# A change to a kernel

A Trainium2 kernel in raw Bass. Each change is traced through the code before it is run; then its result is given, and at the end why.

## The inputs

From the reference program:

~~~python
D_MODEL = 1024
BATCH = 1
SEQ = 1024
DEPTH = 1
N_META = 16
DN_HEAD_DIM = 128
DN_HEADS = D_MODEL // DN_HEAD_DIM
DN_KEY_DIM = DN_HEADS * DN_HEAD_DIM
DN_VAL_DIM = DN_HEADS * DN_HEAD_DIM
QKV_DIM = 2 * DN_KEY_DIM + DN_VAL_DIM
DN_CONV = 4
CHUNK = 64
LEAD_PAD = (-N_META) % CHUNK
POOL_GROUPS = 4
POOL_WINDOWS = (2, 4, 8, 16)
POOL_GROUP_DIM = D_MODEL // 8
POOL_WIDTH = POOL_GROUPS * POOL_GROUP_DIM
POOL_OUT_GROUP = D_MODEL // POOL_GROUPS
N_BRANCHES = 2
SPLIT_SIZES = (QKV_DIM, DN_VAL_DIM, DN_HEADS, DN_HEADS, POOL_WIDTH, N_BRANCHES * D_MODEL)
IN_DIM = QKV_DIM + DN_VAL_DIM + 2 * DN_HEADS + POOL_WIDTH + N_BRANCHES * D_MODEL
D_FF = 256 * ((8 * D_MODEL // 3 + 255) // 256)
FFN_CONV = 3
NORM_EPS = 1e-6
kernel_name = 'hybrid_gdn_pool_meta_block'
_drawn_inputs = setup_inputs
def setup_inputs(seed: int = 0) -> dict:
    key = jax.random.key(seed)
    ks = jax.random.split(key, 16)
    f32 = jnp.float32
    def normal(k, shape, scale):
        return jax.random.normal(k, shape, f32) * scale
    x = normal(ks[0], (BATCH, SEQ, D_MODEL), 1.0)
    meta_tokens = normal(ks[1], (N_META, D_MODEL), 1.0)
    norm_mix = 1.0 + normal(ks[2], (DEPTH, D_MODEL), 0.02)
    w_in = normal(ks[3], (DEPTH, D_MODEL, IN_DIM), D_MODEL ** -0.5)
    conv_qkv = normal(ks[4], (DEPTH, DN_CONV, QKV_DIM), DN_CONV ** -0.5)
    a_log = jnp.log(jax.random.uniform(ks[5], (DEPTH, DN_HEADS), f32, 1.0, 16.0))
    dt = jnp.exp(jax.random.uniform(ks[6], (DEPTH, DN_HEADS), f32, math.log(1e-3), math.log(1e-1)))
    dt_bias = dt + jnp.log(-jnp.expm1(-dt))
    head_norm = 1.0 + normal(ks[7], (DEPTH, DN_HEAD_DIM), 0.02)
    w_pool = normal(ks[8], (DEPTH, POOL_GROUPS, POOL_GROUP_DIM, POOL_OUT_GROUP), POOL_GROUP_DIM ** -0.5)
    pool_scale = 1.0 + normal(ks[9], (DEPTH, D_MODEL), 0.02)
    w_out = normal(ks[10], (DEPTH, D_MODEL, D_MODEL), D_MODEL ** -0.5)
    norm_ffn = 1.0 + normal(ks[11], (DEPTH, D_MODEL), 0.02)
    w_up = normal(ks[12], (DEPTH, D_MODEL, 2 * D_FF), D_MODEL ** -0.5)
    conv_ffn = normal(ks[13], (DEPTH, FFN_CONV, 2 * D_FF), FFN_CONV ** -0.5)
    w_down = normal(ks[14], (DEPTH, D_FF, D_MODEL), D_FF ** -0.5)
    norm_final = 1.0 + normal(ks[15], (D_MODEL,), 0.02)
    return {'x': x, 'meta_tokens': meta_tokens, 'norm_mix': norm_mix, 'w_in': w_in,
            'conv_qkv': conv_qkv, 'a_log': a_log, 'dt_bias': dt_bias, 'head_norm': head_norm,
            'w_pool': w_pool, 'pool_scale': pool_scale, 'w_out': w_out, 'norm_ffn': norm_ffn,
            'w_up': w_up, 'conv_ffn': conv_ffn, 'w_down': w_down, 'norm_final': norm_final}
def setup_inputs(seed=0):
    import zlib
    import numpy as np
    out = dict(_drawn_inputs(seed))
    spreads = {}
    factors = {'norm_mix': 3.842,
     'head_norm': 27.535,
     'pool_scale': 22.164,
     'norm_ffn': 15.14,
     'norm_final': 8.173}
    for name, (base, spread) in spreads.items():
        noise = np.random.default_rng([zlib.crc32(name.encode()), seed]).standard_normal(out[name].shape)
        drawn = base * np.exp(spread * noise) if base else spread * noise
        out[name] = __import__('jax').numpy.asarray(drawn.astype(out[name].dtype))
    for name, factor in factors.items():
        out[name] = (out[name] * factor).astype(out[name].dtype)
    return out
~~~

## The kernel

This version passes the check below. Parts that the changes do not touch are left out, as marked.

~~~python
from contextlib import ExitStack
import numpy as np
import concourse.bass as bass
from concourse import mybir
F32 = mybir.dt.float32
F32R = mybir.dt.float32r
ACT = mybir.ActivationFunctionType
ALU = mybir.AluOpType
AX_X = mybir.AxisListType.X
P = 128
D = 1024
SEQ = 1024
META = 16
KT = D // P
T = META + SEQ
# ... lines 16 to 22 left out
OFF = META - HALO
QKV_TILES = 3 * HEADS
DFF = 2816
FT = DFF // P
# ... lines 27 to 31 left out
AB_COL = Z_COL + D
POOL_COL = AB_COL + 2 * HEADS
GA_COL = POOL_COL + 4 * P
GB_COL = GA_COL + D
# ... lines 36 to 51 left out
OUT_TILES = [0, 1, 2, 3, 4, 5, 0, 1, 2, 6, 7]
W_UP0 = W_OUT + len(OUT_TILES)
W_FFN = W_UP0 + 4
FFN_ITERS = FT // 2
# ... lines 56 to 61 stand in the diff
U_WPOOL = [U_POOL + 9, U_POOL + 12] + [U_POOL + 18 + 3 * j for j in range(6)]
U_ZG = U_POOL + 36
YB_SLOTS = 4
U_OUT = U_ZG + 6 * HEADS
# ... lines 66 to 68 left out
R_CONV, R_PSC, R_HN, R_CF = 0, 96, 104, 105
def constants():
# ... lines 71 to 76 left out
    for g, w in enumerate(WINDOWS):
# ... lines 78 to 86 left out
LAST_Y = DOUBLING[-1]
TOP_X = DOUBLING[-2]
HALF = CH // 2
SQ = CH // 4
# ... lines 91 to 96 stand in the diff
assert sum(FILLS.values()) == 9 * len(PIECES) and FILLS[STEPS[0]] < len(PIECES)
POOL_PLAN = [("tile", 2, (1, 2)), ("pool", 0), ("pool", 1), ("tile", 3, (0,)), ("KK",), ("tile", 3, (1, 2)),
             ("pool", 2), ("pool", 3), ("QK",)] + [("pool", j) for j in range(4, KT)]
OUT_PLAN = [("unit", 0, 0), ("unit", 1, 0), ("OT",), ("unit", 2, 0)] + [("unit", n, b) for b in range(3) for n in (3, 4, 5)]
OUT_PLAN += [("unit", n, b) for n, b in ((0, 1), (0, 2), (1, 1), (1, 2), (6, 0), (7, 0))]
OUT_PLAN += [("unit", 2, 1), ("back", 0), ("unit", 6, 1), ("back", 1), ("forth", 0)]
for _j, _unit in enumerate([("unit", 7, 1), ("unit", 2, 2), ("unit", 6, 2), ("unit", 7, 2), ("up", 0, 0),
# ... lines 104 to 118 left out
FIRST_TOKENS = [-(-(o + w - META) // P) for o, w in BLOCKS]
# ... lines 120 to 125 left out
def hybrid_block(nc, x, meta_tokens, norm_mix, w_in, conv_qkv, a_log, dt_bias, head_norm, w_pool,
                 pool_scale, w_out, norm_ffn, w_up, conv_ffn, w_down, norm_final, consts, out):
    with ExitStack() as ctx:
        def sem(name):
            return ctx.enter_context(nc.semaphore(name))
# ... lines 131 to 143 left out
        w_raw = at("w_raw", [P, SLOTS, D], F32)
        w_hi = at("w_hi", [P, SLOTS, D], F32R)
        w_lo = at("w_lo", [P, SLOTS, D], F32R)
# ... lines 147 to 150 left out
        tiny = at("tiny", [P, 64], F32)
        eps_t = tiny[:, 0:1]
        nss = tiny[:, 8:24]
        oss = tiny[:, 24:32]
        orr = tiny[:, 32:40]
        hdp = tiny[0:16, 40:44]
        gcur = tiny[:, 48:56]
# ... lines 158 to 188 left out
        xt, xs, gmix, prow = plan([
            ("xt", [P, 3, D], F32), ("xs", [P, 2, D], F32), ("gmix", [P, D], F32), ("prow", [P, 3, P], F32)], end[0])
# ... lines 191 to 200 left out
        wp_hi, wp_lo = plan([("wp_hi", [P, D], F32R), ("wp_lo", [P, D], F32R)], last_set + 4 * HEADS * P)
# ... lines 202 to 207 left out
        (h2,) = plan([("h2", [P, KT, D], F32)])
        xg, xv, cg, cv, sg = plan([
            ("xg", [P, TO], F32), ("xv", [P, TO], F32), ("cg", [P, SEQ], F32), ("cv", [P, SEQ], F32),
            ("sg", [P, SEQ], F32)], last_set)
        gffn = sg
        mlp_end = end[0]
        hx, h2m = plan([("hx", [P, 2, D], F32), ("h2m", [HALO, D], F32)], mlp_end)
        (fing,) = plan([("fing", [P, D], F32)], mlp_end)
        a_hi, a_lo, fino = plan([
            ("a_hi", [P, 2, SEQ], F32R), ("a_lo", [P, 2, SEQ], F32R), ("fino", [P, OUT_SLOTS, D], F32)],
            last_set - 4 * KT * TO)
        gb = ctx.enter_context(nc.psum_tensor("gb", [P, 3, 512], F32))
        db = ctx.enter_context(nc.psum_tensor("db", [P, 4, 512], F32))
        mb = ctx.enter_context(nc.psum_tensor("mb", [P, 512], F32))
# ... lines 222 to 224 left out
        yb_d = nc.dram_tensor("yb_d", [D, TO], F32, kind="Internal").ap()
        za_d = nc.dram_tensor("za_d", [D, TO], F32, kind="Internal").ap()
        yg_d = nc.dram_tensor("yg_d", [D, TO], F32, kind="Internal").ap()
        blk_d = nc.dram_tensor("blk_d", [HEADS * P, SQ], F32, kind="Internal").ap()
        sol_d = nc.dram_tensor("sol_d", [HEADS * P, SQ], F32, kind="Internal").ap()
        ot_d = nc.dram_tensor("ot_d", [D, PAD + T], F32, kind="Internal").ap()
        ident = cst[:, C_ID:C_ID + P]
        def square(p):
            return slice(SQ * p, SQ * (p + 1))
        def over_heads(m, n=HEADS):
            return m.unsqueeze(1).broadcast_to([P, n, P])
        def per_head(f, n=HEADS):
            return f.unsqueeze(2).broadcast_to([P, n, P])
# ... lines 238 to 242 left out
        s_zero = sem("s_zero")
        s_prow = sem("s_prow")
        s_hd = sem("s_hd")
        s_prmT = sem("s_prmT")
        s_prm = sem("s_prm")
        s_x = [sem(f"s_x{i}") for i in range(3)]
        s_nsq = sem("s_nsq")
# ... lines 250 to 255 stand in the diff
        s_whi = sem("s_whi")
        s_wlo = sem("s_wlo")
        s_g = sem("s_g")
        s_gfree = sem("s_gfree")
# ... lines 260 to 341 left out
        s_dnfree = sem("s_dnfree")
        s_fg = sem("s_fg")
        s_fsq = sem("s_fsq")
        s_fin = sem("s_fin")
        s_out = [sem(f"s_out{i}") for i in range(OUT_SLOTS)]
        def gain(row, n=KT):
# ... lines 348 to 354 left out
        def dbank(name, h):
            return db[:, 2 * (STEPS.index(name) % 2) + h, :].rearrange("p (m c) -> p m c", m=HEADS // 2)
        def side(m):
            return slice(m % 2 * HALF, m % 2 * HALF + HALF)
# ... lines 359 to 365 stand in the diff
        @block.sync
        def _(sp):
            def load_w(n, src, i=0, per=3, wide=False):
                if n >= SLOTS:
                    sp.wait_ge(s_wlo, n - SLOTS + 1 + per * i)
                dst = w_raw[:, n % SLOTS, :]
                if not wide:
                    dst = dst.rearrange("p (k c) -> p k c", k=KT)
                sp.dma_start(dst, src).then_inc(s_w[n % SLOTS], 16)
# ... lines 375 to 383 stand in the diff
            for j in range(3, KT + 1):
                sp.wait_ge(s_xs, j - 2)
                sp.dma_start(xt[:, j % 3, :], x[0, (j - 1) * P:j * P, :]).then_inc(s_x[j % 3], 16)
                if j in (4, 6):
# ... lines 388 to 393 left out
            for q, g in enumerate(GROUPS):
# ... lines 395 to 408 left out
            def load_row(dst, r, c, done):
                sp.dma_start(dst[:, :, :], rows_d[bass.ds(c * HEADS, HEADS), r, :].unsqueeze(0).broadcast_to([P, HEADS, P])
# ... lines 411 to 436 left out
            for j, c0 in enumerate((Z_COL, GA_COL)):
                load_w(W_ZG + j, cols(w_in, c0))
            sp.wait_ge(s_zero, 4)
# ... lines 440 to 461 left out
            for slot in range(YB_SLOTS):
                sp.wait_ge(s_yb[slot], 16 * KT // YB_SLOTS)
            sp.dma_start(yl[:, :], yb_d[0:P, :]).then_inc(s_yl, 16)
            def chunk_loads(n, last):
# ... lines 466 to 469 left out
                if not last:
# ... lines 471 to 477 left out
            with sp.Fori(0, HEADS - 1) as i:
                blocks_out(i + 1)
                for j, c0 in enumerate((Z_COL, GA_COL, GB_COL)):
# ... lines 481 to 527 left out
            sp.dma_start(gffn[:, :], norm_ffn.broadcast_to([P, D])).then_inc(s_gffn, 16)
            sp.dma_start(h2m[:, :], meta_tokens[OFF:META, :]).then_inc(s_h2x[0], 16)
            for g, (t0, t1) in enumerate(((0, 2), (2, 5), (5, KT))):
                sp.dma_start(h2[:, t0:t1, :], x[0, t0 * P:t1 * P, :].rearrange("(t p) d -> p t d", p=P)
# ... lines 532 to 538 left out
            with sp.Fori(0, FFN_ITERS - 1) as i:
                for j in range(6):
                    if j in (2, 3):
                        load_w(W_FFN + j, w_down[0, bass.ds(2 * P * i + (j - 2) * P, P), :], i, 6, wide=True)
                    else:
                        jj = j if j < 2 else j - 2
                        load_w(W_FFN + j, cols(w_up, up_cols(jj) + 2 * P + 2 * P * i), i, 6)
            for k in range(2):
# ... lines 547 to 562 stand in the diff
            pool.memset(ab_g[:, :], 0.0).then_inc(s_zero, 1)
            pool.wait_ge(s_zero, 2)
            with nc.allow_non_contiguous_dma(reason="sixteen words"):
                pool.dma_start(hdp[8:16, 0:1], dt_bias.rearrange("o h -> h o")).then_inc(s_hd, 16)
                pool.dma_start(hdp[8:16, 1:2], a_log.rearrange("o h -> h o")).then_inc(s_hd, 16)
# ... lines 568 to 583 left out
            pool.memset(pb[:, 0:16], 0.0).then_inc(s_zero, 1)
# ... lines 585 to 602 left out
            def substitute(c):
# ... lines 604 to 607 left out
                pool.drain()
                pool.memset(sol[0:n, ::SUB + 1], 1.0)
                pool.drain()
                pool.wait_ge(s_blk, 32 * c + 32)
                for j in range(SUB - 1):
                    rest = SUB - 1 - j
                    out = upd[0:n, 0:rest * (j + 1)].rearrange("p (r c) -> p r c", c=j + 1)
                    pool.tensor_tensor(out, low[:, j, j + 1:].unsqueeze(2).broadcast_to([n, rest, j + 1]),
                                       inv[:, j, 0:j + 1].unsqueeze(1).broadcast_to([n, rest, j + 1]), ALU.mult)
                    pool.drain()
                    t = pool.tensor_tensor(inv[:, j + 1:, 0:j + 1], inv[:, j + 1:, 0:j + 1], out, ALU.subtract)
                    if j < SUB - 2:
                        pool.drain()
                t.then_inc(s_sol, 1)
            pool.wait_ge(s_spill, 16 * 2 * HEADS)
            pool.memset(bds[:, :, :], 0.0).then_inc(s_zero, 1)
# ... lines 624 to 633 left out
            pool.memset(rr[:, :, :], 0.0).then_inc(s_zero, 1)
            pool.wait_ge(s_tk, 16)
            for slot in range(2):
                pool.wait_ge(s_yb[slot], 16 * KT // YB_SLOTS)
# ... lines 638 to 641 left out
            def chunk(i, last):
                substitute(i + 1)
                if not last:
# ... lines 645 to 661 left out
            with pool.Fori(0, FFN_ITERS - 1) as i:
# ... lines 663 to 667 left out
        def _(pe):
            def w_ready(n, i=0, per=3):
                pe.wait_ge(s_wlo, n + 1 + per * i)
            def unit(n, bank, o, w, k0=0, k1=KT):
                for k in range(k0, k1):
                    w1, w2 = (v[:, n % SLOTS, k * P:(k + 1) * P] for v in (w_hi, w_lo))
                    u1, u2 = (v[:, k, o:o + w] for v in (u_hi, u_lo))
                    for m, (wt, u) in enumerate(((w1, u1), (w1, u2), (w2, u1))):
                        mm = pe.matmul(gb[:, bank, 0:w], wt, u, start=(k == 0 and m == 0),
                                       stop=(k == KT - 1 and m == 2))
                return mm
            def turn_tokens(j):
                pe.wait_ge(s_xs, j + 1)
                n = META if j == 0 else P
                for h in range(2):
                    if j >= 2:
                        pe.wait_ge(s_u, 2 * (j - 2) + h + 1)
                    for k in range(4 * h, 4 * h + 4):
# ... lines 686 to 691 stand in the diff
            later = list(range(FIRST_TOKENS[0] + 1, KT + 1))
            for b, (o, w) in enumerate(BLOCKS):
                for n in range(3):
                    q = 3 * b + n
# ... lines 696 to 698 left out
                    for hf in range(2):
                        if later:
                            turn_tokens(later.pop(0))
                        if n == 0 and hf == 0:
                            pe.wait_ge(s_u, 2 * (FIRST_TOKENS[b] + 1))
                        mm = unit(W_AB + n, n, o, w, 4 * hf, 4 * hf + 4)
                    mm.then_inc(s_g, 1)
                if b == 0:
                    pe.wait_ge(s_prow, 16 * 5)
                    for r, n in enumerate((R_CF, 88, 44)):
                        t = pe.transpose(mb[:, r * P:r * P + n], prow[0:n, r, :], cst[0:n, C_ID:C_ID + n])
# ... lines 710 to 716 left out
            def turn(n, first=False):
# ... lines 718 to 720 left out
                for r, (c0, c1) in enumerate(((0, 4), (4, 8), (8, NCH))):
                    for c in range(c0, c1):
                        t = pe.transpose(db[:, r, (c - c0) * P:(c - c0 + 1) * P], sl[:, c * P:(c + 1) * P], ident)
# ... lines 724 to 735 left out
            for c in range(NCH):
                for m, src in enumerate((ab_beta, ab_g)):
                    t = pe.transpose(mb[:, (m * NCH + c) * 16:(m * NCH + c + 1) * 16],
# ... lines 739 to 743 left out
            pe.matmul(mb[:, 288:288 + NCH * HEADS], cst[:, C_CUM:C_CUM + P], gtok[:, :], start=True, stop=True)
            pe.matmul(mb[:, 360:360 + NCH * HEADS], cst[:, C_CUM + P - 1:C_CUM + P].broadcast_to([P, P]),
# ... lines 746 to 749 left out
            for r, kind in enumerate((GCUM, FKB)):
                t = pe.transpose(mb[0:NCH * HEADS, r * P:(r + 1) * P], gflat(kind), ident)
            t.then_inc(s_rowT, 1)
            def project_pool(q):
# ... lines 754 to 756 left out
                ws = slice(g * 2 * P + (j % 2) * P, g * 2 * P + (j % 2 + 1) * P)
                w1, w2 = (v[:, ws] for v in (wp_hi, wp_lo))
                for b, (o, w) in enumerate(OBLOCKS):
                    pe.wait_ge(s_gfree, U_WPOOL[j] - 3 + b + 1)
                    u1, u2 = (v[:, q // 2 % 2, OFF + o:OFF + o + w] for v in (p_hi, p_lo))
                    for m, (wt, u) in enumerate(((w1, u1), (w1, u2), (w2, u1))):
                        mm = pe.matmul(gb[:, b, 0:w], wt, u, start=(m == 0), stop=(m == 2))
# ... lines 764 to 766 left out
            def step(name, c, freed):
                bank = 2 * (STEPS.index(name) % 2)
                def each(inputs, op, tiles=False):
                    for h in range(2):
# ... lines 771 to 776 left out
                        for m in range(4):
                            t = op(db[:, bank + h, m * P:(m + 1) * P], 4 * h + m)
                        t.then_inc(s_ps[name], 1)
                def squares(inputs, op):
                    for h in range(2):
# ... lines 782 to 786 left out
                        for m in range(4 * h, 4 * h + 4):
                            t = op(db[:, bank, m * SQ:(m + 1) * SQ], m)
# ... lines 789 to 886 left out
            def chunk(i):
                for k, name in enumerate(STEPS):
# ... lines 889 to 904 left out
            def back(j):
                n, c0 = (HALO, 0) if j == 0 else (P, HALO + (j - 1) * P)
                for h in range(2):
                    if j >= 1:
                        pe.wait_ge(s_h2, 2 * (j - 1) + h + 1)
                    for k in range(4):
                        t = pe.transpose(db[0:n, h, k * P:(k + 1) * P], ht[:, 4 * h + k, c0:c0 + n], ident)
                    t.then_inc(s_h2T, 1)
            def forth(j):
                n = HALO if j == 0 else P
                pe.wait_ge(s_hx, j + 1)
                for h in range(2):
                    if j >= 1:
                        pe.wait_ge(s_u2, 2 * (j - 1) + h + 1)
                    for k in range(4 * h, 4 * h + 4):
                        t = pe.transpose(db[:, 2 + h, k % 4 * P:k % 4 * P + n], hx[0:n, j % 2, k * P:(k + 1) * P],
# ... lines 921 to 923 left out
            for kind, *tile in OUT_PLAN:
                if kind == "unit":
# ... lines 926 to 930 left out
                    for hf in range(2):
                        if (n, b) in FIRST_OF_BLOCK:
                            pe.wait_ge(s_y, 2 * b + hf + 1)
                        mm = unit(k, q % 3, o, w, 4 * hf, 4 * hf + 4)
# ... lines 935 to 954 left out
            def up(n, before, i=0):
                w_ready(n, i, 6)
                for b, (o, w) in enumerate(OBLOCKS):
                    pe.wait_ge(s_gfree, before + b - 2 + 12 * i)
                    unit(n, b, o, w).then_inc(s_g, 1)
            def down_part(n, u, q):
                t, half = divmod(u, 2)
                a1, a2 = (v[:, q, t * P:(t + 1) * P] for v in (a_hi, a_lo))
                w1, w2 = (v[:, (n + q) % SLOTS, half * 512:(half + 1) * 512] for v in (w_hi, w_lo))
                for m, (a, wt) in enumerate(((a1, w1), (a1, w2), (a2, w1))):
                    mm = pe.matmul(down_bank(u, n == W_LAST), a, wt, start=(q == 0 and m == 0), stop=(q == 1 and m == 2))
                return mm
            def down(n, i):
# ... lines 968 to 975 stand in the diff
                up(W_UP0 + j, U_UP0 + 3 * j)
            with pe.Fori(0, FFN_ITERS - 1) as i:
                up(W_FFN, U_FFN, i)
                up(W_FFN + 1, U_FFN + 3, i)
# ... lines 980 to 982 left out
                pe.wait_ge(s_dnfree, 16 * i + 2 * KT)
            w_ready(W_LAST + 1)
            pe.wait_ge(s_alo, FT - 1)
            for u in range(KT):
                if u == 4:
                    pe.wait_ge(s_gfree, U_FFN + 12 * (FFN_ITERS - 1))
                down_part(W_LAST, u, 0)
            for u in range(2 * KT):
                if u % KT == 0:
                    pe.wait_ge(s_alo, FT + u // KT)
                if u >= KT:
                    pe.wait_ge(s_dnfree, 16 * (FFN_ITERS - 1) + u - KT + 1)
# ... lines 995 to 997 left out
        def _(act):
            def w_high(n, i=0, per=3):
                act.wait_ge(s_w[n % SLOTS], 16 * (n // SLOTS + 1) + 16 * (per // 3) * i)
                act.activation(wp_hi[:, :] if n == W_WPOOL else w_hi[:, n % SLOTS, :], w_raw[:, n % SLOTS, :],
                               ACT.Copy).then_inc(s_whi, 1)
            def root(j, n, src, junk, done):
                act.activation(junk, src, ACT.Square, accum_out=nss[0:n, j:j + 1])
                act.drain()
                act.activation(nss[0:n, j:j + 1], nss[0:n, j:j + 1], ACT.Sqrt, bias=eps_t[0:n, :],
                               scale=1.0 / D).then_inc(done, 1)
            def norm_root(j):
                n = META if j == 0 else P
# ... lines 1010 to 1012 left out
                root(j, n, xt[0:n, j % 3, :], xs[0:n, j % 2, :], s_nsq)
            def ab_taken(b):
                o, w = BLOCKS[b]
                act.wait_ge(s_g, 3 * b + 1)
                act.activation(ab_beta[:, PAD + o:PAD + o + w], gb[0:16, 0, 0:w], ACT.Copy)
                act.activation(ab_t[:, PAD + o:PAD + o + w], gb[0:16, 0, 0:w], ACT.Identity,
                               bias=hdp[:, 0:1]).then_inc(s_gfree, 1)
            def qkv_taken(n, b):
                o, w = BLOCKS[b]
                act.wait_ge(s_g, 3 * b + n + 2)
                act.activation(xb[:, n, 3 + o:3 + o + w], gb[:, n + 1, 0:w], ACT.Copy).then_inc(s_gfree, 1)
            act.wait_ge(s_zero, 1)
            act.activation(tiny[:, 56:57], eps_t, ACT.Sqrt)
            norm_root(0)
# ... lines 1027 to 1032 stand in the diff
                    act.activation(u_hi[:, 4 * h:4 * h + 4, c0:c0 + n], tbank(2 * (j % 2) + h, n),
                                   ACT.Copy).then_inc(s_uhi, 1)
                if j in (2, 3, 5):
                    w_high(W_AB + (2, 3, 5).index(j))
                elif j == 6:
                    act.wait_ge(s_hd, 32)
                    act.wait_ge(s_zero, 3)
                    ab_taken(0)
            for b in range(3):
# ... lines 1042 to 1049 left out
                if b == 0:
                    act.wait_ge(s_prmT, 1)
                    for r, (p0, m) in enumerate(((0, R_CF), (R_CF, 88), (R_CF + 88, 44))):
                        act.activation(prm[:, p0:p0 + m], mb[:, r * P:r * P + m], ACT.Copy).then_inc(s_prm, 1)
            def beta_sigmoid():
                act.activation(ab_beta[:, PAD:], ab_beta[:, PAD:], ACT.Sigmoid)
            def softplus_parts():
                act.activation(ab_g[:, PAD:], ab_t[:, PAD:], ACT.Abs)
                act.activation(hdp[:, 2:3], hdp[:, 1:2], ACT.Exp)
                act.drain()
                act.activation(ab_g[:, PAD:], ab_g[:, PAD:], ACT.Exp, scale=-1.0)
                act.activation(ab_t[:, PAD:], ab_t[:, PAD:], ACT.Relu)
            def softplus_log():
                act.activation(ab_g[:, PAD:], ab_g[:, PAD:], ACT.Ln, bias=1.0).then_inc(s_na, 1)
# ... lines 1064 to 1069 left out
            def by_tokens(n, kind):
# ... lines 1071 to 1077 left out
                for r, (c0, c1) in enumerate(((0, 4), (4, 8), (8, NCH))):
                    act.wait_ge(s_tmps, 3 * n + r + 1)
                    if kind != "v":
                        q = act.activation(sq[:, c0:c1, :].rearrange("p c d -> p (c d)"), db[:, r, 0:(c1 - c0) * P],
                                           ACT.Square)
                    if kind != "q":
                        t = act.activation(tm[:, c0:c1, :].rearrange("p c d -> p (c d)"), db[:, r, 0:(c1 - c0) * P],
                                           ACT.Copy)
                if kind != "v":
                    q.then_inc(s_sq, 1)
                if kind == "q":
                    t = act.activation(tiny[:, 57:58], tiny[:, 57:58], ACT.Copy)
# ... lines 1090 to 1094 left out
            def qkv_tile(j, i=0, kind="q"):
# ... lines 1096 to 1099 left out
                for b, (o, w) in enumerate(BLOCKS):
# ... lines 1101 to 1103 left out
                    act.activation(xb[:, j % 3, 3 + o:3 + o + w], gb[:, b, 0:w], ACT.Copy).then_inc(s_gfree, 1)
# ... lines 1105 to 1108 left out
            for b, (o, w) in enumerate(BLOCKS):
                act.wait_ge(s_g, U_QKV + 6 + b + 1)
                act.activation(xb[:, 2, 3 + o:3 + o + w], gb[:, b, 0:w], ACT.Copy).then_inc(s_gfree, 1)
# ... lines 1112 to 1127 left out
            def exponentials():
                act.wait_ge(s_gsb, 1)
                act.activation(gtmp[:, 2, :], gtmp[:, 0, :], ACT.Exp)
                act.activation(gflat(EGT), mb[:, 360:360 + NCH * HEADS], ACT.Exp)
                act.wait_ge(s_ssq, 2 * HEADS)
                act.activation(gtmp[:, 1, :].rearrange("p (h c) -> p h c", h=HEADS), ssq[:, HEADS:2 * HEADS, :], ACT.Ln,
                               bias=eps_t)
                act.drain()
                act.activation(ssq[:, 0:2 * HEADS, :], ssq[:, 0:2 * HEADS, :], ACT.Sqrt, bias=eps_t).then_inc(s_exp, 1)
# ... lines 1137 to 1140 left out
            def scale_pool(j):
                tile = 2 * GROUPS[j // 2] + j % 2
                slot = j % YB_SLOTS
                if j >= YB_SLOTS:
                    act.wait_ge(s_yb[slot], 16 * (j // YB_SLOTS))
                for b, (o, w) in enumerate(OBLOCKS):
                    act.wait_ge(s_g, U_WPOOL[j] + b + 1)
                    act.activation(ybs[:, slot, o:o + w], gb[:, b, 0:w], ACT.Copy,
                                   scale=gain(R_PSC + tile, 1)).then_inc(s_gfree, 1)
                act.wait_ge(s_gfree, U_WPOOL[j] + 3)
                act.dma_start(yb_d[tile * P:(tile + 1) * P, :], ybs[:, slot, :]).then_inc(s_yb[slot], 16)
            for q, group in enumerate(GROUPS):
# ... lines 1153 to 1155 left out
                for b, (o, w) in enumerate(BLOCKS):
# ... lines 1157 to 1159 left out
                    act.activation(px[:, 16 + o:16 + o + w], gb[:, b, 0:w], ACT.Copy).then_inc(s_gfree, 1)
# ... lines 1161 to 1166 left out
                elif q == 1:
                    act.wait_ge(s_rowT, 1)
                    act.activation(rowsb[:, :, :].rearrange("p r t -> p (r t)"), mb[0:NCH * HEADS, 0:2 * P],
                                   ACT.Copy).then_inc(s_rowc, 1)
# ... lines 1171 to 1181 left out
                act.activation(p_hi[:, q % 2, :], pool_out(group)[:, 16:], ACT.Copy).then_inc(s_phi, 1)
# ... lines 1183 to 1188 left out
            for slot in range(YB_SLOTS):
                act.wait_ge(s_yb[slot], 16 * KT // YB_SLOTS)
            def copy_halves(name, dst, c):
                for h in range(2):
                    act.wait_ge(s_ps[name], 2 * c + h + 1)
                    act.activation(heads(dst, h), dbank(name, h), ACT.Copy).then_inc(s_ev[name], 1)
            def act_step(name, c, last=False):
                if name == "Y1" and not last:
                    decays(c + 1)
                elif name == "Y0":
                    act.wait_ge(s_ps["V"], 2 * c)
                    act.wait_ge(s_tt, c)
                    for p in range(2):
                        act.activation(tth[square(p), :, square(p)], tts[square(p), :, :], ACT.Copy)
                    for p in range(P // SQ):
                        t = act.activation(rr[square(p), :, square(p)], rrs[square(p), :, :], ACT.Copy)
# ... lines 1205 to 1207 left out
                elif name == "O":
                    for h in range(2):
                        act.wait_ge(s_ps[name], 2 * c + h + 1)
                        act.activation(heads(ots, h), dbank(name, h), ACT.Square).then_inc(s_osq, 1)
                        act.activation(heads(orx, h), dbank(name, h), ACT.Copy).then_inc(s_ev[name], 1)
                elif name == "SU":
                    act.wait_ge(s_oss, c + 1)
                    act.activation(orr, oss, ACT.Sqrt, bias=eps_t, scale=1.0 / P).then_inc(s_ort, 1)
# ... lines 1216 to 1220 left out
            def gates(u, i):
                t, b = divmod(u, 3)
                o, w = OBLOCKS[b]
                if t == 0:
                    act.wait_ge(s_z, 3 * i + b + 1)
                    act.activation(zs[:, o:o + w], gb[:, b, 0:w], ACT.Sigmoid).then_inc(s_zsig, 1)
                else:
# ... lines 1228 to 1233 left out
                    act.activation(gs[:, o:o + w], gb[:, b, 0:w], ACT.Sigmoid).then_inc(s_gfree, 1)
# ... lines 1235 to 1239 left out
            def chunk(i, last):
                for name in STEPS:
                    act_step(name, i if name in REC else i + 1, last)
# ... lines 1243 to 1249 left out
            def y_high(b):
                o, w = OBLOCKS[b]
                for hf in range(2):
                    ks = slice(4 * hf, 4 * hf + 4)
                    act.wait_ge(s_y1, 2 * b + hf + 1)
                    act.activation(u_hi[:, ks, o:o + w], yo[b % 2][:, ks, :], ACT.Copy).then_inc(s_yhi, 1)
            def high2(j):
                n, c0 = (HALO, 0) if j == 0 else (P, HALO + (j - 1) * P)
                for h in range(2):
                    act.wait_ge(s_hnt, 2 * j + h + 1)
                    act.activation(u_hi[:, 4 * h:4 * h + 4, c0:c0 + n], tbank(2 + h, n), ACT.Copy).then_inc(s_u2hi, 1)
            def root2(j):
# ... lines 1262 to 1265 left out
                root(j, n, h2m[:, :] if j == 0 else h2[:, j - 1, :], hx[0:n, j % 2, :], s_h2sq)
# ... lines 1267 to 1272 left out
            for kind, *tile in OUT_PLAN:
                if kind == "OT":
                    act_step("OT", NCH - 1)
                elif kind == "unit":
# ... lines 1277 to 1281 left out
                    act.activation(ht[:, n, o:o + w], gb[:, q % 3, 0:w], ACT.Copy).then_inc(s_gfree, 1)
# ... lines 1283 to 1285 left out
                elif kind == "up":
# ... lines 1287 to 1289 left out
                    act.activation((xg, xv)[n][:, o:o + w], gb[:, q % 3, 0:w], ACT.Copy).then_inc(s_gfree, 1)
# ... lines 1291 to 1298 left out
            def take(j, before, i=0):
                dst = xg if j % 2 == 0 else xv
                for b, (o, w) in enumerate(OBLOCKS):
                    act.wait_ge(s_g, before + b + 1 + 12 * i)
                    act.activation(dst[:, o:o + w], gb[:, b, 0:w], ACT.Copy).then_inc(s_gfree, 1)
            def gate(p):
# ... lines 1305 to 1307 left out
                act.activation(sg[:, :], cg[:, :], ACT.Silu).then_inc(s_sg, 1)
            def high(p, q, turns=None):
# ... lines 1310 to 1312 left out
                act.activation(a_hi[:, q, :], cv[:, :], ACT.Copy).then_inc(s_ahi, 1)
# ... lines 1314 to 1326 left out
            with act.Fori(0, FFN_ITERS - 1) as i:
# ... lines 1328 to 1344 left out
                act.wait_ge(s_cv, 2 * i + 3)
                take(1, U_FFN + 9, i)
            gate(FT - 1)
            for hf in range(2):
# ... lines 1349 to 1357 stand in the diff
                dve.drain()
            def scale(j):
                n = META if j == 0 else P
# ... lines 1361 to 1371 stand in the diff
                for h in range(2):
                    dve.wait_ge(s_uhi, 2 * j + h + 1)
                    dst = slice(4 * h, 4 * h + 4), slice(c0, c0 + n)
                    dve.tensor_tensor(u_lo[:, dst[0], dst[1]], tbank(2 * (j % 2) + h, n),
# ... lines 1376 to 1378 left out
            def conv(n, slot, taken=None):
# ... lines 1380 to 1384 left out
                dve.tensor_scalar(cacc[:, :], xb[:, slot, 3:3 + T], tap(taps - 1), None, ALU.mult)
                for j in range(taps - 2, -1, -1):
                    drain()
                    t = dve.scalar_tensor_tensor(cacc[:, :], xb[:, slot, j:j + T], tap(j), cacc[:, :],
# ... lines 1389 to 1394 left out
            dve.wait_ge(s_zero, 3)
# ... lines 1396 to 1407 left out
            drain()
            dve.tensor_scalar(ab_g[:, PAD:], ab_g[:, PAD:], hdp[:, 2:3], -1.0, ALU.mult, ALU.mult).then_inc(s_ab, 1)
            conv(QKV_TILES - 1, (QKV_TILES - 1) % 3)
            def by_chunk(m):
                return mb[:, m * NCH * 16:(m + 1) * NCH * 16].rearrange("p (c k) -> p c k", k=16)
            def cumulate():
# ... lines 1414 to 1417 left out
                dve.tensor_copy(gflat(GCUM), mb[:, 288:288 + NCH * HEADS])
                drain()
                dve.tensor_tensor(gtmp[:, 0, :], mb[:, 360:360 + NCH * HEADS], gflat(GCUM), ALU.subtract).then_inc(s_gsb, 1)
            def factors():
                dve.wait_ge(s_exp, 1)
                dve.reciprocal(ssq[:, 0:2 * HEADS, :], ssq[:, 0:2 * HEADS, :])
                drain()
# ... lines 1425 to 1431 left out
                drain()
                dve.tensor_tensor(fac[:, FQ2], fac[:, FQ], fac[:, FQ], ALU.mult)
                dve.scalar_tensor_tensor(fac[:, GLN], lk, 0.5, fac[:, GCUM], ALU.mult, ALU.add).then_inc(s_fac, 1)
                drain()
# ... lines 1436 to 1453 left out
            def dsquares(name):
                return db[:, 2 * (STEPS.index(name) % 2), 0:HEADS * SQ].rearrange("p (m c) -> p m c", m=HEADS)
            def dve_step(name, c, last=False):
# ... lines 1457 to 1467 left out
                elif name == "X0":
                    dve.wait_ge(s_ps[name], 2 * c)
                    dve.tensor_tensor(xms, dsquares(name), cst[:, C_LV:C_LV + SQ].unsqueeze(1).broadcast_to(
                        [P, HEADS, SQ]), ALU.mult).then_inc(s_ev[name], 2)
                elif name == "Y0":
                    dve.wait_ge(s_ps[name], 2 * c)
                    dve.tensor_tensor(rrs[:, :, :], rrs[:, :, :], dsquares(name), ALU.subtract).then_inc(s_ev[name], 2)
                    drain()
# ... lines 1476 to 1503 left out
                elif name == "P1":
# ... lines 1505 to 1507 left out
                    if not last:
# ... lines 1509 to 1514 left out
                elif name == "SU":
                    drain()
# ... lines 1517 to 1519 left out
            def output_sums(c):
                dve.wait_ge(s_osq, 2 * c + 2)
                dve.tensor_reduce(oss, ots[:, :, :], AX_X, ALU.add)
                drain()
                dve.tensor_tensor(oss, oss, factor(FQ2, c), ALU.mult).then_inc(s_oss, 1)
            def output_scale(c):
                dve.wait_ge(s_ort, c + 1)
                dve.reciprocal(orr, orr)
                drain()
                dve.tensor_tensor(orr, orr, factor(FQ, c), ALU.mult)
                drain()
# ... lines 1531 to 1533 left out
            for q, g in enumerate(GROUPS):
# ... lines 1535 to 1538 left out
                for k in range(g + 1):
                    dst = (pa, pb)[k % 2]
                    dve.tensor_tensor(dst[:, 16:], src[:, 16:], src[:, 16 - 2 ** k:16 + T - 2 ** k], ALU.add)
                    drain()
# ... lines 1543 to 1545 left out
                drain()
                dve.tensor_tensor(dst[:, 16:32], dst[:, 16:32], cst[:, C_INV + 16 * g:C_INV + 16 * g + 16], ALU.mult)
                drain()
# ... lines 1549 to 1554 left out
                drain()
# ... lines 1556 to 1564 left out
            drain()
# ... lines 1566 to 1568 left out
            drain()
            decays(1)
            dve.drain().then_inc(s_ev[LAST_Y], 2)
            def first_inverse():
                dve.wait_ge(s_bd, 16)
                dve.wait_ge(s_zero, 5)
# ... lines 1575 to 1591 left out
            def chunk(i, last):
                for name in STEPS:
# ... lines 1594 to 1596 left out
                    if not last and name == "Y0":
                        key_rows(i + 2)
                    elif not last and name == "X1":
# ... lines 1600 to 1606 left out
            def y_parts(b, kept, loaded):
                o, w = OBLOCKS[b]
                for ks in FEATURE_HALVES:
                    if b or ks.stop < KT:
                        yield ks, loaded[b % 2][:, ks, :]
                    else:
                        yield slice(ks.start, KT - 1), loaded[0][:, ks.start:KT - 1, :]
                        yield slice(KT - 1, KT), kept[:, o:o + w].unsqueeze(1)
            def y_low(b):
# ... lines 1616 to 1621 left out
                drain()
# ... lines 1623 to 1626 left out
                for hf, ks in enumerate(FEATURE_HALVES):
                    dve.wait_ge(s_yhi, 2 * b + hf + 1)
# ... lines 1629 to 1636 left out
            def residual(j):
                n = HALO if j == 0 else P
                for h in range(2):
                    dst = h2m[:, h * 512:(h + 1) * 512] if j == 0 else h2[:, j - 1, h * 512:(h + 1) * 512]
                    dve.wait_ge(s_h2x[j // 3], 32 if j < 3 else 16)
                    dve.wait_ge(s_h2T, 2 * j + h + 1)
                    dve.tensor_tensor(dst, dst, db[0:n, h, :], ALU.add).then_inc(s_h2, 1)
            def scale2(j):
                n = HALO if j == 0 else P
                dve.wait_ge(s_h2sq, j + 1)
                dve.reciprocal(nss[0:n, j:j + 1], nss[0:n, j:j + 1])
                drain()
                dve.scalar_tensor_tensor(hx[0:n, j % 2, :], h2m[:, :] if j == 0 else h2[:, j - 1, :], nss[0:n, j:j + 1],
                                         gffn[0:n, :], ALU.mult, ALU.mult).then_inc(s_hx, 1)
            dve.wait_ge(s_gffn, 16)
            def low2(j):
                n, c0 = (HALO, 0) if j == 0 else (P, HALO + (j - 1) * P)
                for h in range(2):
                    dve.wait_ge(s_u2hi, 2 * j + h + 1)
                    dst = slice(4 * h, 4 * h + 4), slice(c0, c0 + n)
# ... lines 1657 to 1667 left out
            def conv3(dst, src, f, done, c0=0, c1=SEQ):
# ... lines 1669 to 1671 left out
                drain()
                dve.scalar_tensor_tensor(dst[:, c0:c1], src[:, c0 + 1:c1 + 1], tap(1), dst[:, c0:c1], ALU.mult, ALU.add)
                drain()
                dve.scalar_tensor_tensor(dst[:, c0:c1], src[:, c0:c1], tap(0), dst[:, c0:c1], ALU.mult,
                                         ALU.add).then_inc(done, 1)
            def conv3_between(dst, src, f, done, i):
# ... lines 1678 to 1681 left out
                drain()
                dve.scalar_tensor_tensor(dst[:, :], src[:, 1:SEQ + 1], tap(1), dst[:, :], ALU.mult, ALU.add)
                add_down(i, 1, 2)
                drain()
# ... lines 1686 to 1688 left out
            def hidden(p, taken, more=3, downs=None):
# ... lines 1690 to 1698 left out
                drain()
                dve.wait_ge(s_sg, p + 1)
                dve.tensor_tensor(cv[:, :], cv[:, :], sg[:, :], ALU.mult).then_inc(s_act, 1)
# ... lines 1702 to 1704 left out
            def add_down(i, u0, u1):
                for u in range(u0, u1):
                    t, half = divmod(u, 2)
                    dve.wait_ge(s_dn, 16 * i + u + 1)
                    dst = h2[:, t, half * 512:(half + 1) * 512]
                    dve.tensor_tensor(dst, dst, down_bank(u, isinstance(i, int) and i == FFN_ITERS - 1), ALU.add).then_inc(s_dnfree, 1)
            hidden(0, U_UP0 + 5, 1)
            low(0, 0)
            with dve.Fori(0, FFN_ITERS - 1) as i:
# ... lines 1714 to 1718 left out
            dve.wait_ge(s_gfree, U_FFN - 3 + 12 * (FFN_ITERS - 1))
            dve.wait_ge(s_sg, FT - 1)
            conv3(cg, xg, FT - 1, s_cg)
            for hf in range(2):
                c0, c1 = hf * SEQ // 2, (hf + 1) * SEQ // 2
                dve.wait_ge(s_gfree, U_FFN - 1 + hf + 12 * (FFN_ITERS - 1))
                conv3(cv, xv, 2 * FT - 1, s_cv, c0, c1)
                drain()
                dve.wait_ge(s_sg, FT)
                dve.tensor_tensor(cv[:, c0:c1], cv[:, c0:c1], sg[:, c0:c1], ALU.mult).then_inc(s_act, 1)
            for hf in range(2):
                c0, c1 = hf * SEQ // 2, (hf + 1) * SEQ // 2
                dve.wait_ge(s_ahi, FT + hf)
                dve.tensor_tensor(a_lo[:, 1, c0:c1], cv[:, c0:c1], a_hi[:, 1, c0:c1].bitcast(F32),
                                  ALU.subtract).then_inc(s_alo, 1)
            def final(t):
                dve.wait_ge(s_fsq, t + 1)
                dve.reciprocal(nss[:, t:t + 1], nss[:, t:t + 1])
# ... lines 1737 to 1744 stand in the diff
                if t:
                    final(t - 1)
            final(KT - 1)
def kernel(**inputs):
    import concourse.bacc as bacc
    from concourse.bass_utils import run_bass_kernel_spmd
    names = ["x", "meta_tokens", "norm_mix", "w_in", "conv_qkv", "a_log", "dt_bias", "head_norm", "w_pool",
# ... lines 1752 to 1757 left out
    args.append(nc.dram_tensor("out_h", (1, SEQ, D), F32, kind="ExternalOutput").ap())
# ... lines 1759 to 1761 left out
~~~

## The check

Each version is built for the chip and then run in the instruction-level simulator with its race detector on. The run must end, and the outputs must be finite and agree with the reference within bounds. A version can fail by a data race, a semaphore race, a deadlock, NaN or inf, wrong values, a read of memory that it has not written, or a refusal by the build. The simulator fills memory that was never written with NaN and refuses most reads of bytes that still belong to an earlier tile.

## Change 1, to the kernel above

~~~diff
--- before.py
+++ after.py
@@ -56,6 +56,7 @@
 W_LAST = W_FFN + 6 * (FFN_ITERS - 1)
 SLOTS = 3
 OUT_SLOTS = 4
+DOWN_BANKS = 5
 U_QKV = 3
 U_POOL = U_QKV + 3 * QKV_TILES
 U_GROUP = [U_POOL, U_POOL + 3, U_POOL + 6, U_POOL + 15]
@@ -91,6 +92,7 @@
 assert LEVELS == [SQ // 2, SQ, HALF] and SQ == 32
 PREP_STEPS = [s for s in STEPS if s not in REC and s not in DOUBLING]
 PIECES = [(0, 3), (3, 6), (6, 8)]
+HALVES = slice(0, D // 2), slice(D // 2, D)
 FEATURE_HALVES = slice(0, KT // 2), slice(KT // 2, KT)
 FILLS = {"KK": 2, "P1": 2, "V": 2, "O": 3, "SU": 2, "QK": 2, "OT": 3, "X0": 2, "Y0": 2, "X1": 2, "Y1": 2, "X2": 1,
          "Y2": 2}
@@ -250,6 +252,8 @@
         s_xs = sem("s_xs")
         s_nt = sem("s_nt")
         s_gmix = sem("s_gmix")
+        s_gmx = sem("s_gmx")
+        s_gmc = sem("s_gmc")
         s_uhi = sem("s_uhi")
         s_u = sem("s_u")
         s_w = [sem(f"s_w{i}") for i in range(SLOTS)]
@@ -359,7 +363,9 @@
         def tbank(b, n):
             return db[:, b, :].rearrange("p (k c) -> p k c", k=4)[:, :, 0:n]
         def down_bank(u, last=False):
-            if not last or u % 8 < 4:
+            if not last:
+                return db[:, u % DOWN_BANKS, :] if u % DOWN_BANKS < 4 else mb[:, :]
+            if u % 8 < 4:
                 return db[:, u % 4, :]
             return gb[:, u % 4, :] if u % 4 < 3 else mb[:, :]
         block = ctx.enter_context(nc.Block())
@@ -375,9 +381,8 @@
             def cols(w, c0):
                 return w[0, :, bass.ds(c0, P)].rearrange("(k p) c -> p k c", p=P)
             sp.dma_start(xt[0:META, 0, :], meta_tokens).then_inc(s_x[0], 16)
-            sp.dma_start(gmix[0:META, :], norm_mix.broadcast_to([META, D])).then_inc(s_gmix, 16)
+            sp.dma_start(gmix[0:1, :], norm_mix).then_inc(s_gmix, 16)
             sp.dma_start(xt[:, 1, :], x[0, 0:P, :]).then_inc(s_x[1], 16)
-            sp.dma_start(gmix[META:, :], norm_mix.broadcast_to([P - META, D])).then_inc(s_gmix, 16)
             sp.dma_start(cst[:, C_ID:C_ID + P], consts[:, C_ID:C_ID + P]).then_inc(s_const, 16)
             sp.dma_start(xt[:, 2, :], x[0, P:2 * P, :]).then_inc(s_x[2], 16)
             load_w(W_AB, cols(w_in, AB_COL))
@@ -547,16 +552,22 @@
                 load_w(W_LAST + k, w_down[0, (FT - 2 + k) * P:(FT - 1 + k) * P, :], wide=True)
             sp.dma_start(fing[:, :], norm_final.rearrange("(o d) -> o d", o=1).broadcast_to([P, D])
                          ).then_inc(s_fg, 16)
-            for t in range(KT):
+            for t in range(KT - 1):
                 sp.wait_ge(s_fin, t + 1)
                 sp.dma_start(out[0, t * P:(t + 1) * P, :], fino[:, t % OUT_SLOTS, :]
                              ).then_inc(s_out[t % OUT_SLOTS], 16)
+            t = KT - 1
+            for hf, half in enumerate(HALVES):
+                sp.wait_ge(s_fin, KT + hf)
+                sp.dma_start(out[0, t * P:(t + 1) * P, half], fino[:, t % OUT_SLOTS, half]
+                             ).then_inc(s_out[t % OUT_SLOTS], 16)
             for slot in range(OUT_SLOTS):
-                sp.wait_ge(s_out[slot], 16 * KT // OUT_SLOTS)
+                sp.wait_ge(s_out[slot], 16 * KT // OUT_SLOTS + (16 if slot == t % OUT_SLOTS else 0))
         @block.gpsimd
         def _(pool):
             pool.memset(tiny[:, :], 0.0)
             pool.drain()
+            pool.memset(tiny[0:1, 58:59], 1.0)
             pool.memset(eps_t, EPS).then_inc(s_zero, 1)
             pool.memset(prow[:, :, :], 0.0)
             pool.memset(ab_beta[:, :], 0.0)
@@ -686,6 +697,11 @@
                         t = pe.transpose(db[:, 2 * (j % 2) + h, k % 4 * P:k % 4 * P + n],
                                          xs[0:n, j % 2, k * P:(k + 1) * P], cst[0:n, C_ID:C_ID + n])
                     t.then_inc(s_nt, 1)
+            pe.wait_ge(s_zero, 1)
+            pe.wait_ge(s_gmix, 16)
+            for hf, half in enumerate(HALVES):
+                pe.matmul(gb[:, hf, :], tiny[0:1, 58:59].broadcast_to([1, P]), gmix[0:1, half], start=True, stop=True
+                          ).then_inc(s_gmx, 1)
             pe.wait_ge(s_const, 16)
             for j in range(FIRST_TOKENS[0] + 1):
                 turn_tokens(j)
@@ -968,8 +984,8 @@
                 w_ready(n + 1, i, 6)
                 pe.wait_ge(s_alo, 2 * i + 2)
                 for u in range(2 * KT):
-                    if u > 3:
-                        pe.wait_ge(s_dnfree, 16 * i + u - 3)
+                    if u >= DOWN_BANKS:
+                        pe.wait_ge(s_dnfree, 16 * i + u - DOWN_BANKS + 1)
                     down_part(n, u, 0)
                     down_part(n, u, 1).then_inc(s_dn, 1)
             for j in range(2, 4):
@@ -1027,6 +1043,9 @@
             for j in range(KT + 1):
                 if j < KT:
                     norm_root(j + 1)
+                if j == 0:
+                    act.wait_ge(s_gmx, 2)
+                    act.activation(gmix[:, :], gb[:, 0:2, :].rearrange("p b c -> p (b c)"), ACT.Copy).then_inc(s_gmc, 1)
                 n, c0 = (META, 0) if j == 0 else (P, META + (j - 1) * P)
                 for h in range(2):
                     act.wait_ge(s_nt, 2 * j + h + 1)
@@ -1349,9 +1368,20 @@
                 cols = slice(hf * SEQ // 2, (hf + 1) * SEQ // 2)
                 act.wait_ge(s_act, FT + hf)
                 act.activation(a_hi[:, 1, cols], cv[:, cols], ACT.Copy).then_inc(s_ahi, 1)
-            for t in range(KT):
+            act.activation(tiny[:, 56:57], eps_t, ACT.Sqrt)
+            for t in range(KT - 1):
                 act.wait_ge(s_dnfree, 16 * (FFN_ITERS - 1) + 2 * t + 2)
                 root(t, P, h2[:, t, :], sg[:, :], s_fsq)
+            t = KT - 1
+            for hf, half in enumerate(HALVES):
+                act.wait_ge(s_dnfree, 16 * (FFN_ITERS - 1) + 2 * t + 1 + hf)
+                act.activation(sg[:, half], h2[:, t, half], ACT.Square, accum_out=nss[:, t + hf:t + hf + 1])
+                if hf == 0:
+                    act.drain()
+                    act.activation(nss[:, t:t + 1], nss[:, t:t + 1], ACT.Identity, bias=eps_t, scale=1.0 / D)
+            act.drain()
+            act.activation(nss[:, t:t + 1], nss[:, t + 1:t + 2], ACT.Sqrt, bias=nss[:, t:t + 1],
+                           scale=1.0 / D).then_inc(s_fsq, 1)
         @block.vector
         def _(dve):
             def drain():
@@ -1361,11 +1391,14 @@
                 dve.wait_ge(s_nsq, j + 1)
                 dve.reciprocal(nss[0:n, j:j + 1], nss[0:n, j:j + 1])
                 drain()
-                dve.scalar_tensor_tensor(xs[0:n, j % 2, :], xt[0:n, j % 3, :], nss[0:n, j:j + 1], gmix[0:n, :],
+                gain = gb[0:n, 0:2, :].rearrange("p b c -> p (b c)") if j < 2 else gmix[:, :]
+                dve.scalar_tensor_tensor(xs[0:n, j % 2, :], xt[0:n, j % 3, :], nss[0:n, j:j + 1], gain,
                                          ALU.mult, ALU.mult).then_inc(s_xs, 1)
-            dve.wait_ge(s_gmix, 32)
+            dve.wait_ge(s_gmx, 2)
             scale(0)
             for j in range(KT + 1):
+                if j == 1:
+                    dve.wait_ge(s_gmc, 1)
                 if j < KT:
                     scale(j + 1)
                 n, c0 = (META, 0) if j == 0 else (P, META + (j - 1) * P)
@@ -1737,8 +1770,9 @@
                 drain()
                 if t >= OUT_SLOTS:
                     dve.wait_ge(s_out[t % OUT_SLOTS], 16 * (t // OUT_SLOTS))
-                dve.scalar_tensor_tensor(fino[:, t % OUT_SLOTS, :], h2[:, t, :], nss[:, t:t + 1], fing[:, :],
-                                         ALU.mult, ALU.mult).then_inc(s_fin, 1)
+                for half in HALVES if t == KT - 1 else [slice(0, D)]:
+                    dve.scalar_tensor_tensor(fino[:, t % OUT_SLOTS, half], h2[:, t, half], nss[:, t:t + 1],
+                                             fing[:, half], ALU.mult, ALU.mult).then_inc(s_fin, 1)
             dve.wait_ge(s_fg, 16)
             for t in range(KT):
                 add_down(FFN_ITERS - 1, 2 * t, 2 * t + 2)
~~~

### Trace

1. Hunks in order.
- `DOWN_BANKS = 5`; `HALVES` = columns 0:512, 512:1024; semaphores `s_gmx`, `s_gmc`.
- `down_bank`: loop trips rotate over `db` banks 0-3 and `mb`.
- SP: `gmix` gets row 0 only; `s_gmix` ends at 16. The last output tile leaves in two DMAs; the final `s_out` wait grows for slot 3.
- Pool: `tiny[0:1, 58:59]` set to 1.0.
- PE: two K=1 matmuls broadcast the gain into `gb` banks 0-1. The `down` wait is recounted for 5 banks.
- ACT: copies `gb[:, 0:2, :]` into `gmix` at j=0; a dummy Sqrt; the last `root` is split in halves over `nss` columns 7, 8.
- DVE: `scale(0)`, `scale(1)` read the gain from `gb`; new waits; `final(7)` in halves.

2. The ones operand. Is `tiny[0:1, 58:59]` written before PE reads it? PE waits `s_zero >= 1`, which rides on the next memset, `pool.memset(eps_t, EPS).then_inc(s_zero, 1)`. The Trainium skill, GPSIMD Engine Reference, warns that consecutive Pool instructions are no barrier between cores. Partition 0 belongs to core 0 in both memsets, the core works through them in turn, and the second completes only when all cores have finished. The earlier zeroing of `tiny` is fenced by `pool.drain()`. This is ordered on the chip.

3. The matmul operands. lhsT is `[1, 128]` with step 0, rhs `gmix[0:1, half]` is `[1, 512]`, both F32 in SBUF from partition 0. The output `gb[:, hf, :]` is 128 × 512 fp32, exactly one bank, with `start=True`. Row 0 is covered by `pe.wait_ge(s_gmix, 16)`, one DMA on that semaphore. `s_gmx` reaches 2 and both readers wait for 2, the full count. Nothing illegal appears here.

4. The readers of `gb` banks 0-1. There are three new ones.
- DVE `scale(0)`: partitions 0:16, both banks.
- DVE `scale(1)`: n = 128, all partitions, both banks. It is issued at j=0 of the DVE loop, since the `s_gmc` wait stands under `if j == 1`.
- ACT: `act.activation(gmix[:, :], gb[:, 0:2, :]...)`, all partitions, both banks.
Each DVE instruction has one PSUM tensor input, which is allowed.

5. ACT order by hand: `norm_root(0)` raises `s_nsq` to 1; at j=0 `norm_root(1)` raises it to 2; then `act.wait_ge(s_gmx, 2)`; then the copy out of `gb`; then `act.wait_ge(s_nt, ...)`. The copy waits on PE only.
DVE order: `dve.wait_ge(s_gmx, 2)`, `scale(0)` after `s_nsq >= 1`, `scale(1)` after `s_nsq >= 2`, a reciprocal, `drain()`, then the `scalar_tensor_tensor` reading `gb`.

6. Does anything keep ACT's read apart from DVE's two reads? ACT to DVE: `s_gmc` is first waited on at j=1, before `scale(2)`, after both PSUM reads. DVE to ACT: the copy would need `s_xs >= 2` or something derived from it. `norm_root` has three lines left out (1010 to 1012). A wait there for j=1 could at most cover `scale(0)`, because `scale(1)` needs `s_nsq >= 2`, which `norm_root(1)` itself produces. So the copy cannot follow `scale(1)` through any wait in `norm_root(1)`, and no wait stands between that call and the copy except `s_gmx`. The two reads are unordered on every schedule.

7. Is a read beside a read a fault? The Trainium skill, PSUM — Partial Sum Buffer, states that any two engines on one bank × quadrant at once raise a collision error, ScalarE read with VectorE read included, and that the readers get wrong data. Both reads span 128 partitions of banks 0 and 1. The timing is also close: both are released by the end of `norm_root(1)`, the copy runs 1024 elements at about 0.83 ns each, and DVE starts after one small reciprocal and a drain. This is a PSUM bank conflict in the prologue.

8. Overwrite of `gb` by `unit(W_AB + n, n, ...)`. The first unit waits `s_u >= 2 * (FIRST_TOKENS[0] + 1)`, at least 2. DVE raises `s_u` for j=0 after `scale(1)` and after `s_uhi`, which ACT raises behind its copy; DVE's j=1 also waits `s_gmc`. The units therefore follow all three readers. ACT's write of `gmix` row 0 follows PE's read through `s_gmx >= 2`, and `scale(2)` reads `gmix` after `s_gmc >= 1`. These close.

9. Five-bank rotation. u = 0..15 maps to db0, db1, db2, db3, mb, db0, ..., u=9 mb, u=14 mb, u=15 db0. Trip i=0: u=5 waits `s_dnfree >= 1` (add of u=0, db0); u=9 waits 5 (u=4, mb); u=15 waits 11 (u=10, db0). Trip i=4, u=9: 69 = 64 + 5, the add of u=4. DVE's `add_down` calls the same `down_bank`. Between trips, `pe.wait_ge(s_dnfree, 16 * i + 2 * KT)` ends each trip with all 16 adds done, so u=0 on db0 after u=15 on db0 is safe, as is the last pass with `mb` at u=7. Each group opens with `start` at q=0, m=0. The first write of `mb` in trip 0 follows `s_alo >= 2`; its last printed readers are prologue steps, and any later ones are in lines left out.

10. Split final norm. FFN_ITERS = 11, base 160. hf=0 waits `s_dnfree >= 175`, the add of u=14; hf=1 waits 176, u=15. DVE runs `add_down(10, 14, 16)`, `final(6)`, `final(7)`, so no cycle. Column 7 becomes S0/D + eps, then sqrt(S1/D + S0/D + eps), which is the correct value. The Identity write to column 7 and the Square's accumulator in column 8 are fenced by `act.drain()` before the Sqrt. Column 8 lies inside `nss` (16 columns); its last reader `scale2(8)` precedes the DVE adds. The dummy Sqrt writes `tiny[:, 56:57]`, which no printed line reads. `sg[:, 0:512]` is rewritten after root 6's Square, behind that root's drain.

11. Output counts. `s_fin` is 1..7 for t=0..6, then 8 and 9; SP waits `KT + hf` = 8, 9. Slot 3 receives t=3 and two halves, 48 = 32 + 16. DVE's wait `s_out[3] >= 16` comes before either half is written, so only t=3's DMA can meet it. The counts agree.

12. Weighing. The tail, the rotation and the overwrite of `gb` all close on printed waits. The one open item is steps 6 and 7: ACT's copy and DVE's `scale(1)`, possibly `scale(0)` too, read the same two PSUM banks with no semaphore between them, in the first microseconds of the run. It rests on printed lines only. The doubt is whether the detector counts a read against a read in PSUM; if it does not, the values are right and the run passes. The forecast is a bank conflict reported as a data race.

Verdict before the run: it fails with a data race (chance of passing: 30 in 100).

### Result

The version failed with a data race.

~~~text
PsumBankConflict: PSUM bank conflict (core 0): DVE READ(gb) and the earlier Activation READ(gb) both use PSUM bank 0, partitions 0-31, and nothing orders them: the earlier instruction is Activation instruction #6 and engine DVE is only synchronized with Activation instructions through #3.
Prior Instruction I-4991 : ACT Activation wait:S[s_gmx]>=2 out=[dt.float32@gmix_92_set:[[1024, 128], [1, 1024]]] in=[dt.float32@gb_set:[[1536, 128], [1, 1024]], 0, 1, 0] func=ActivationFunctionType.Copy  update:S[s_gmc]++1
Current Instruction I-6427 : DVE TensorScalarPtr out=[dt.float32@xs_91_set:[[2048, 16], [1, 1024]]] in=[dt.float32@xt_90_set:[[3072, 16], [1, 1024]], dt.float32@tiny_58_set+8:[[64, 16], [1, 1]], dt.float32@gb_set:[[1536, 16], [1, 1024]]] op0=AluOpType.mult reverse0=False op1=AluOpType.mult reverse1=False apply_transpose=False is_tensor_scalar_addr=False is_scalar_tensor_tensor=True is_tensor_tensor_scan=False negate_second_output=False  update:S[s_xs]++1
~~~

## Trying a fix

Steps 6 and 7 found it: Activation #6 is the `gmix` copy, the DVE read on 16 partitions is `scale(0)`, and #3 is likely `norm_root(0)`'s Sqrt. `scale(1)` is equally exposed. The copy must follow both reads, so it needs `s_xs >= 2`.

~~~diff
--- before.py
+++ after.py
@@ -1046,4 +1046,5 @@
                 if j == 0:
                     act.wait_ge(s_gmx, 2)
+                    act.wait_ge(s_xs, 2)
                     act.activation(gmix[:, :], gb[:, 0:2, :].rearrange("p b c -> p (b c)"), ACT.Copy).then_inc(s_gmc, 1)
                 n, c0 = (META, 0) if j == 0 else (P, META + (j - 1) * P)
~~~

`s_xs` reaches 2 when `scale(1)` completes, so both DVE reads of `gb` precede the copy. No cycle shows: `scale(1)` needs `s_nsq >= 2`, raised before the wait, and the third increment of `s_xs` comes after `s_gmc`. The run stopped in the prologue, so the five-bank rotation and the split tail are untested; left-out users of `mb` are the main risk, though the printed waits there close. Chance of passing: 87 in 100.

The patched version passed the check.

The run confirms that `act.wait_ge(s_xs, 2)` orders both VectorE reads before the copy and that the wait is not circular; the patched version was not run on a chip. The patch cures the fault. It gives up the overlap of the copy with `scale(0)` and `scale(1)`, and keeps the whole change. That the copy "must follow both reads" was too strict: by the rule, `dve.wait_ge(s_gmc, 1)` before `scale(0)` would order the same reads the other way round (not run). The rotation and the split tail passed with it, but no run tested either alone.

## Why change 1 failed

The rule that decides is in the Trainium skill, PSUM — Partial Sum Buffer: two engines may not touch one bank × quadrant unordered, a read against a read included.

Before the change the gain came to `gmix` in SBUF by DMA, and `scale` read it there behind `dve.wait_ge(s_gmix, 32)`, so these lines had no PSUM bank to share.

By that page a chip would raise `PSUM_COLLISION` where the two reads overlap in time, and the readers would mostly get wrong data (not run).

The trace in hindsight. The forecast was right. Steps 6 and 7 decided it, and both hold.

The trace led with `scale(1)`; the message names `scale(0)`, which step 12 held as "possibly". The result settles two doubts: the left-out lines of `norm_root` do not put the copy behind `scale(0)`, and the detector does count a PSUM read against a read.

Step 8 rested on the unprinted increment of `s_u`. Step 9 rested on left-out lines for later readers of `mb`. The patched version keeps the rotation and the tail and passes, which clears them in the simulator only.

To carry over. When a change lets two of TensorE, ScalarE and VectorE touch one PSUM bank × quadrant, two readers included, check that semaphore waits, directly or through other engines, order every such pair of instructions, the first included; a shared wait on the matmul does not order two readers against each other.
